# A change to a kernel

A Trainium2 kernel in raw Bass. Each change is traced through the code before it is run; then its result is given, and at the end why.

## The inputs

From the reference program:

~~~python
D_MODEL = 1024
BATCH = 1
SEQ = 512
DEPTH = 1
GLA_HEADS = 4
GLA_DK = 128
GLA_DV = 256
GLA_KW = GLA_HEADS * GLA_DK
GLA_VW = GLA_HEADS * GLA_DV
GATE_RANK = 16
GATE_NORMALIZER = 16.0
GLA_CHUNK = 64
CONV_WIDTH = 1024
CONV_GROUPS = 8
CONV_K = 3
PLE_DIM = 256
EPS = 1e-6
SPLITS = [GLA_KW, GLA_KW, GLA_VW, GLA_VW, GATE_RANK,
          CONV_WIDTH, CONV_WIDTH, CONV_WIDTH, CONV_WIDTH,
          D_MODEL, D_MODEL]
IN_COLS = sum(SPLITS)
MLSTM_HEADS = 4
MLSTM_DH = 128
MLSTM_W = MLSTM_HEADS * MLSTM_DH
MLSTM_CHUNK = 128
CONV_W = 5
N_MGATES = 4 * MLSTM_HEADS
DIFF_HEADS = 4
DIFF_DH = 64
DIFF_DV = 2 * DIFF_DH
DIFF_QK_W = DIFF_HEADS * 2 * DIFF_DH
DIFF_W = DIFF_HEADS * DIFF_DV
Q_BLOCK = 128
OFF_MQ = 0
OFF_MK = OFF_MQ + MLSTM_W
OFF_MV = OFF_MK + MLSTM_W
OFF_MO = OFF_MV + MLSTM_W
OFF_MG = OFF_MO + MLSTM_W
OFF_DQ = OFF_MG + N_MGATES
OFF_DK = OFF_DQ + DIFF_QK_W
OFF_DV = OFF_DK + DIFF_QK_W
OFF_GATE = OFF_DV + DIFF_W
N_BRANCH = 2
N_EXPERTS = 16
def setup_inputs(seed=0):
    out = dict(first_inputs(seed))
    for name, value in second_inputs(seed + 1).items():
        if name != "x":
            out[name + "_2"] = value
    return out
def setup_inputs(seed=0):
    import zlib
    import numpy as np
    out = dict(_drawn_inputs(seed))
    spreads = {}
    factors = {'b_merge': 8.0,
     'b_gk': 8.0,
     'gla_norm_g': 2.814,
     'norm_ple_g': 4.002,
     'norm_mix_g_2': 4.399,
     'conv_b_2': 63.433,
     'mlstm_norm_g_2': 24.998,
     'diff_norm_g_2': 8.0,
     'norm_ffn_g_2': 5.709,
     'norm_f_g_2': 31.003}
    for name, (base, spread) in spreads.items():
        noise = np.random.default_rng([zlib.crc32(name.encode()), seed]).standard_normal(out[name].shape)
        drawn = base * np.exp(spread * noise) if base else spread * noise
        out[name] = __import__('jax').numpy.asarray(drawn.astype(out[name].dtype))
    for name, factor in factors.items():
        out[name] = (out[name] * factor).astype(out[name].dtype)
    return out
~~~

## The kernel

This version passes the check below. Parts that the changes do not touch are left out, as marked.

~~~python
import math
from contextlib import ExitStack
import concourse.bass as bass
from concourse import mybir
F32 = mybir.dt.float32
F32R = mybir.dt.float32r
I32 = mybir.dt.int32
ALU = mybir.AluOpType
ACT = mybir.ActivationFunctionType
AX = mybir.AxisListType.X
P = 128
S = 512
TT = S // P
D = 1024
# ... lines 15 to 27 left out
NH, DDH, DDV = 4, 64, 128
LAM_INIT = 0.8 - 0.6 * math.exp(-0.3 * 0)
NE, CAP, FF = 16, 64, 2048
# ... lines 31 to 76 left out
        self.name, self.i, self.nk, self.bank, self.k0 = name, i, nk, bank, k0
# ... lines 78 to 92 left out
    def columns(name, i, w, off, bank=None):
# ... lines 94 to 100 left out
    def halves(name, w, banks=(None,)):
# ... lines 102 to 172 left out
    when, at = [], -1
# ... lines 174 to 180 left out
        at = max(at, -1 if n < SLOTS else want, free)
# ... lines 182 to 200 left out
class Steps:
    def __init__(self, sem, names, rounds=1):
        self.base = 0
        if isinstance(sem, Steps):
            self.base, sem = sem.base + sem.rounds * len(sem.names), sem.sem
        self.sem, self.names, self.rounds, self.next = sem, list(names), rounds, 0
        self.index = {n: k for k, n in enumerate(self.names)}
        assert len(self.index) == len(self.names)
    def done(self, instruction, name):
        assert self.next < len(self.names) * self.rounds, name
        want = self.names[self.next % len(self.names)]
        assert want == name, (name, want)
        self.next += 1
        instruction.then_inc(self.sem, 1)
    def count(self, name, i=0):
        return self.base + i * len(self.names) + (self.index[name] + 1)
def kernel_program(nc, xT_in, pT_in, table, tri_in, gla_mask_in, rstm_in, negm_in, m01_in, dist_in, tiles_in,
                   wgk_in, gkw_in, mgw_in, selg_in, diff_lam_2, w_router_2, experts_in, norm_f_g_2, x3_store, rows_store, out):
    ctx = ExitStack()
    with ctx:
        base = (nc.sbuf_base + 31) // 32 * 32
        def at(name, shape, kb, dt=F32):
            n = 4
            for d in shape[1:]:
                n *= d
            kb += 16 if kb >= 192 else 0
            assert base + kb * KB + n <= nc.sbuf_usable_end, (name, kb, n)
            return nc.alloc_sbuf_tensor_at(name, shape, dt, offset=base + int(kb * KB))
        def sem(name):
            return ctx.enter_context(nc.semaphore(name))
# ... lines 231 to 294 left out
        dgf = at("dgf", [P, TT, P], 200.5)
        rf = at("rf", [P, S], 202.5)
# ... lines 297 to 338 left out
        ring_a = at("ring_a", [P, RING_A + LATE, FF], 80)
        ring_b = at("ring_b", [P, RING_B, FF], 0)
        x2 = at("x2", [P, TT, D], 64)
# ... lines 342 to 348 stand in the diff
        selm = at("selm", [P, 32], 206.125)
        lg = at("lg", [P, TT, NE], 206.25)
        aff = at("aff", [P, TT, NE], 206.5)
        pos = at("pos", [P, TT, NE], 206.75)
        esm = at("esm", [P, 64], 207)
# ... lines 354 to 372 left out
        pickg = at("pickg", [P, TT, 2, CAP], 197.5)
        hid = at("hid", [P, 2, S], 201.5)
# ... lines 375 to 380 stand in the diff
        ident = at("ident", [P, P], 192)
        ones = at("ones", [P, P], 192.5)
        vec = at("vec", [P, NVEC], 193)
        eps = at("eps", [P, 1], 193.625)
        warm = at("warm", [P, 1], 193.6875)
        gf2 = at("gf2", [P, KD], 193.75)
        sm = at("sm", [P, 64], 194)
        dsm = at("dsm", [P, 64], 194.25)
# ... lines 389 to 394 stand in the diff
        def glog(i):
            return glog_b[:, i, :] if i < 2 else glog_a[:, (0, 4, 5, 1, 2, 3)[i - 2], :]
# ... lines 397 to 409 left out
        set_pool = Steps(sem("constants"), ["eps", "ones", "reset1", "reset"])
        set_act = Steps(sem("setup_act"), ["warm", "root"])
        set_dve = Steps(sem("setup_dve"), ["gf2", "gks", "mgs"])
        u_act = Steps(sem("mix_act"), [f"hi{k}" for k in range(KD)] + [f"sq{k}" for k in range(KD)] + ["root"])
        u_dve = Steps(sem("mix_dve"), [f"lo{k}" for k in range(KD)] + [f"sum{k}" for k in range(5, KD)] + ["sum", "R"])
        u_pool = Steps(sem("mix_pool"), [f"sum{k}" for k in range(1, 4)])
        u_pe = Steps(sem("mix_pe"), ["sum"])
# ... lines 417 to 421 left out
        gk_dve = Steps(sem("gate_dve"), [f"min{h}" for h in range(GH)]
                       + [f"{a}{h}" for h in range(GH) for a in ("sum", "scan")])
# ... lines 424 to 431 left out
        ss_act = Steps(sem("gla_squares"), [f"ss{h}" for h in range(GH)] + ["root"], 4)
        rs_dve = Steps(sem("gla_rstd"), ["rstd"], 4)
# ... lines 434 to 445 left out
        o1_pool = Steps(u_pool, [f"sum{k}" for k in range(1, KD)])
        p_act = Steps(sem("p_act"), ["hi0", "hi1"])
        p_dve = Steps(sem("p_dve"), ["lo0", "lo1"])
        r_one = Steps(sem("ple_sum"), ["sum", "R"])
        pr_act = Steps(sem("ple_root"), ["root"])
        pr_dve = Steps(sem("ple_rstd"), ["rstd", "dg", "R"])
# ... lines 452 to 454 left out
        f_one = Steps(sem("final_sum"), ["sum", "gates", "R"])
        fn_act = Steps(pr_act, ["root"])
        fn_dve = Steps(pr_dve, ["ma", "mb", "v", "rstd", "dg", "R", "gates"])
# ... lines 458 to 470 left out
        r_dve = Steps(gk_dve, ["f", "lf", "bf", "bb", "c", "mf", "mb", "g0", "g1", "l0", "l1", "am",
                                        "mo0", "mo1", "mi", "mi0", "mi1", "s0", "s1", "gm", "mt", "a1", "a2",
                                        "a3", "spd"])
        r_act = Steps(gk_act, ["bias", "abs", "exp", "ln", "sp", "nm", "e1", "e2", "e3", "cols0", "cols1", "spb"])
# ... lines 475 to 492 left out
        f_ag = Steps(o1_dve, [f"ag{m}" for m in range(MH * TT)] + ["rstd"])
        f_act = Steps(dc_act, ["root", "sig"])
# ... lines 495 to 505 left out
        d_a = Steps(l_cs, ["rec", "rl", "p", "a"], 16)
# ... lines 507 to 509 left out
        d_q = Steps(ss_act, ["q0", "q1", "q2", "q3", "root"], 4)
        d_r = Steps(l_arg, ["rstd"], 4)
# ... lines 512 to 520 left out
        s_rw = sem("router_in")
        s_tri = sem("triangle_in")
        s_g = sem("gain_in")
# ... lines 524 to 530 stand in the diff
        s_ring = [sem(f"ring_in{s}") for s in range(RING + EXTRA + 1)]
        s_used = sem("ring_used")
        x_pe = Steps(sem("gather_pe"), ["gather", "xgTa", "xgT"], 16)
        x_act = Steps(sem("gather_act"), ["xga", "xg"], 16)
        x_dve = Steps(sem("gather_dve"), [f"picks{t}" for t in range(TT)] + ["pick", "xea", "xe"], 16)
# ... lines 536 to 548 stand in the diff
            return dsm[:, c:c + width]
        def state_chunks(d):
            return list(range(TT)) if d == 0 else list(range(TT))[::-1]
        def mrow(h, d):
            return 32 * d + h
        def turn(name, i, first, count):
            k = SLOT.get((name, i), -1) - first
            return k if SLOT.get((name, i)) is not None and 0 <= k < count else None
# ... lines 557 to 592 left out
        def _(sp):
# ... lines 594 to 598 left out
            def load_weights(first, last):
                for m in range(first, last):
                    g, n = MOVES[m]
                    if g == ONCE:
                        sp.wait_ge(t_pe.sem, t_pe.count("thrT"))
# ... lines 604 to 646 left out
            for i, row in enumerate((2, 0, 1)):
                stage_done(sp, "out2", 2 * i + 3)
                load_weights(RING_A + row, RING_A + row + 1)
                load_weights(RING_A + row + 3, RING_A + row + 4)
            sp.wait_ge(t_pe.sem, t_pe.count("x3"))
# ... lines 652 to 658 stand in the diff
                sp.dma_start(out[0, t * P:(t + 1) * P, :], fin[:, t, :]).then_inc(s_store[t % 2], 16)
            for t in range(2):
                sp.wait_ge(s_store[t], 32)
        @block.gpsimd
        def _(pool):
            set_pool.done(pool.memset(eps[:, :], EPS), "eps")
# ... lines 665 to 668 left out
            for k in range(1, 4):
                pool.wait_ge(u_act.sem, u_act.count(f"sq{k}"))
                if k > 1:
                    pool.wait_ge(u_pool.sem, u_pool.count(f"sum{k - 1}"))
                a = xsq[:, 0, :] if k == 1 else xacc[:, :]
                u_pool.done(pool.tensor_tensor(xacc[:, :], a, xsq[:, k, :], ALU.add), f"sum{k}")
            for k in range(1, KD):
                pool.wait_ge(o1_act.sem, o1_act.count(f"sq{k}"))
                if k > 1:
                    pool.wait_ge(o1_pool.sem, o1_pool.count(f"sum{k - 1}"))
                a = psq[:, 0, :] if k == 1 else pacc[:, :]
                o1_pool.done(pool.tensor_tensor(pacc[:, :], a, psq[:, k % 2, :], ALU.add), f"sum{k}")
# ... lines 681 to 707 left out
            t_pool.done(pool.memset(rwg[:, :, :], 0.0), "zero")
# ... lines 709 to 715 left out
            t_pool.done(pool.iota(iot[:, :], pattern=[[1, CAP]], base=1, channel_multiplier=0,
                                  allow_small_or_imprecise_dtypes=True), "iota")
# ... lines 718 to 724 stand in the diff
                            f"y{t}")
        @block.scalar
        def _(act):
            act.dma_start(vec[:, :], table[:, P:P + NVEC]).then_inc(s_vec, 16)
            act.dma_start(ident[:, :], table[:, 0:P]).then_inc(s_table, 16)
            act.wait_ge(set_pool.sem, set_pool.count("eps"))
            set_act.done(act.activation(warm[:, :], eps[:, :], ACT.Copy), "warm")
# ... lines 732 to 739 left out
            def evict(gr):
# ... lines 741 to 755 left out
                elif name in ("ga", "gc"):
# ... lines 757 to 759 left out
                    read1(gr, scr[c][:, 0:S], ACT.Sigmoid, bias=vcol("merge", 8 * c + i))
# ... lines 761 to 763 left out
                elif name == "out":
                    read_done(act, "out", i)
                    o1_act.done(act.activation(g_hi[:, i, :], x1[:, i, :], ACT.Copy, scale=vcol("ple", i)), f"hi{i}")
                    if i >= 3:
                        act.wait_ge(o1_pool.sem, o1_pool.count(f"sum{i - 2}"))
# ... lines 769 to 852 left out
            def normed(i):
                act.wait_ge(rs_dve.sem, rs_dve.count("rstd", i))
# ... lines 855 to 875 left out
            def gate_rows():
                act.wait_ge(r_dve.sem, r_dve.count("s1"))
# ... lines 878 to 933 left out
            def biases(h):
# ... lines 935 to 939 left out
                d_al.done(act.activation(alih[:, :], alibi[:, :], ACT.Copy,
                                         scale=-(2.0 ** (-8 * (h + 1) / NH)) * DDH ** 0.5), "al")
            def attention(k):
# ... lines 943 to 954 left out
                if k >= 4 and (k - 4) % TT == TT - 1:
                    h = (k - 4) // TT
                    act.wait_ge(d_r.sem, d_r.count("rstd", h))
                    for c in range(TT):
                        d_od.done(act.activation(od[:, c, :], ps[:, 5 + h % 2, c * P:(c + 1) * P], ACT.Copy,
                                                 scale=dsm[:, 48 + c:49 + c]), f"o{c}")
# ... lines 961 to 973 left out
            def route_square(k):
                if k == 0:
                    act.wait_ge(do_lo.sem, do_lo.count("lo", NH - 1))
                elif k == 4:
                    act.wait_ge(t_pe.sem, t_pe.count("partA"))
                read_done(act, "out2", k)
                t_act.done(act.activation(rsq[:, k % 4, :], xT[:, k, :], ACT.Square), f"sq{k}")
            def chain(name, i):
# ... lines 982 to 999 left out
                elif (name, i) == ("proj", 4):
                    act.wait_ge(r_one.sem, r_one.count("sum"))
# ... lines 1002 to 1052 left out
            for k in range(KD):
                act.wait_ge(s_xk[k // 2], 16)
                u_act.done(act.activation(u_hi[:, k, :], x_in[:, k, :], ACT.Copy, scale=vcol("mix", k)), f"hi{k}")
# ... lines 1056 to 1062 left out
            act.wait_ge(u_pe.sem, u_pe.count("sum"))
            act.wait_ge(set_pool.sem, set_pool.count("eps"))
            u_act.done(act.activation(R[:, :], ps[:, 7, :], ACT.Sqrt, bias=eps[:, :], scale=1.0 / D), "root")
            for gr in STREAM:
# ... lines 1067 to 1079 left out
                    k = gr.i
                    act.wait_ge(s_p, 16)
                    p_act.done(act.activation(pT_hi[:, k, :], pT_raw[:, k, :], ACT.Copy), f"hi{k}")
# ... lines 1083 to 1090 stand in the diff
            for t, b in enumerate((0, 4, 6, 0)):
                act.wait_ge(t_pe.sem, t_pe.count(f"x{t}"))
                t_act.done(act.activation(x2[:, t, :].rearrange("p (d c) -> p d c", d=2), ps[:, b:b + 2, :], ACT.Copy), f"x{t}")
            act.wait_ge(s_tri, 16)
            t_act.done(act.activation(tri_r[:, :], tri_raw[:, :], ACT.Copy), "tri")
            t_act.done(act.activation(ones_r[:, :], ones[:, :], ACT.Copy), "ones")
# ... lines 1097 to 1101 left out
            for e in range(NE - 1):
                used(act, e, 7)
                for q in range(2):
                    e_act.done(act.activation(hid[:, q, :], ps[:, q, :], ACT.Silu), f"s{q}")
                gathered(e + 1)
                act.wait_ge(e_pe.sem, e_pe.count("hT", e))
                e_act.done(act.activation(hidT[:, 0, :, :], ps[:, 6, :], ACT.Copy), "hT0")
                act.wait_ge(e_pe.sem, e_pe.count("place", e))
                e_act.done(act.activation(place[:, :], ps[:, 5, :], ACT.Copy), "place")
                used(act, e, 23)
                e_act.done(act.activation(ye[:, :], ps[:, 4, :], ACT.Copy), "ye")
            used(act, NE - 1, 7)
            for q in range(2):
                last_act.done(act.activation(hid[:, q, :], ps[:, q, :], ACT.Silu), f"s{q}")
            act.dma_start(gbc[:, :], norm_f_g_2.partition_broadcast(P)).then_inc(s_g, 16)
# ... lines 1117 to 1129 stand in the diff
                        z_act.done(act.activation(zsq[:, t, :], acc[:, t, 0:S], ACT.Square, accum_out=esm[:, 16 + t:17 + t]),
                                   f"l{t}")
            act.wait_ge(z_dve.sem, z_dve.count("bias"))
            for t, b in enumerate((6, 7, 0, 1)):
                if t != 2:
                    act.wait_ge(last_pe.sem, last_pe.count(f"r{t}"))
                    half = ps[:, b, :]
                else:
                    act.wait_ge(z_dve.sem, z_dve.count(f"all{t}"))
                    half = acc[:, t, S:D]
                z_act.done(act.activation(zsq[:, TT + t, :], half, ACT.Square, accum_out=esm[:, 24 + t:25 + t]), f"r{t}")
# ... lines 1141 to 1147 stand in the diff
        def _(dve):
            def split1(n):
# ... lines 1150 to 1156 left out
            def low(out, value, high):
                return dve.tensor_tensor(out, value, high.bitcast(F32), ALU.subtract)
            def evict(gr):
# ... lines 1160 to 1189 left out
                elif name == "zc":
# ... lines 1191 to 1197 left out
                    cv_dve.done(low(yc_lo[:, i, :], y[:, 0:S], yc_hi[:, i, :]), "lo")
                    dve.wait_ge(cv_dve.sem, cv_dve.count("lo", i))
                elif name in ("ya", "yc"):
# ... lines 1201 to 1204 left out
                    if c:
# ... lines 1206 to 1209 left out
                        me_dve.done(low(e_lo[:, i, :], scr[3][:, 0:S], e_hi[:, i, :]), "lo")
# ... lines 1211 to 1220 left out
                elif name == "gate":
                    if i == 0:
                        dve.wait_ge(pr_act.sem, pr_act.count("root"))
# ... lines 1224 to 1280 left out
                elif name == "out2":
# ... lines 1282 to 1285 left out
                    if i == KD - 1:
                        dve.wait_ge(t_pe.sem, t_pe.count("partB"))
                        t_dve.done(dve.tensor_copy(lpart[:, :], ps[:, 2, :]), "part")
# ... lines 1289 to 1297 left out
            def log_gates():
# ... lines 1299 to 1302 left out
                for h in range(GH):
# ... lines 1304 to 1306 left out
                    dve.wait_ge(gk_dve.sem, gk_dve.count(f"sum{h}"))
# ... lines 1308 to 1340 left out
                a_dve.done(dve.copy_predicated(scoresT[:, :, :], gla_mask[:, :, :], tiles4(ps[:, 6, :])), "at")
# ... lines 1342 to 1351 left out
            def root(i):
                dve.wait_ge(ss_act.sem, ss_act.count("root", i))
# ... lines 1354 to 1369 left out
            def link(steps, ins, name):
                steps.done(ins, name)
                dve.wait_ge(steps.sem, steps.count(name))
# ... lines 1373 to 1377 left out
            def gate_forget():
                dve.wait_ge(r_act.sem, r_act.count("bias"))
# ... lines 1380 to 1406 left out
                link(r_dve, dve.tensor_tensor(sp_, g_, mi, ALU.add), "s0")
                link(r_dve, dve.tensor_tensor(sp_, sp_, mo, ALU.subtract), "s1")
# ... lines 1409 to 1422 left out
            def final_norm():
                dve.wait_ge(f_one.sem, f_one.count("sum"))
# ... lines 1425 to 1429 left out
                dve.wait_ge(fn_act.sem, fn_act.count("root"))
# ... lines 1431 to 1517 left out
            def mlstm_scale():
                dve.wait_ge(f_act.sem, f_act.count("root"))
# ... lines 1520 to 1545 left out
            def attention(k):
                if k >= 4 and (k - 4) % TT == TT - 1:
                    h = (k - 4) // TT
                    dve.wait_ge(d_q.sem, d_q.count("root", h))
                    d_r.done(dve.reciprocal(dsm[:, 48:52], dsm[:, 44:48]), "rstd")
                if k < ND:
# ... lines 1552 to 1557 left out
                    bias = alih[:, (TT - 1 - q) * P:(TT - 1 - q) * P + S]
# ... lines 1559 to 1563 left out
                if 0 <= k - 1 < ND:
# ... lines 1565 to 1567 left out
                    dve.wait_ge(d_a.sem, d_a.count("rec", n))
# ... lines 1569 to 1583 left out
            def chain(name, i):
# ... lines 1585 to 1633 left out
                elif (name, i) == ("ub", 3):
                    dve.wait_ge(t_pe.sem, t_pe.count("rf"))
                    link(t_dve, dve.tensor_copy(rf[:, :], ps[:, 2, :]), "rf")
# ... lines 1637 to 1653 left out
            def part(k):
# ... lines 1655 to 1673 left out
            for k in range(5, KD):
                dve.wait_ge(u_act.sem, u_act.count(f"sq{k}"))
                if k > 5:
                    dve.wait_ge(u_dve.sem, u_dve.count(f"sum{k - 1}"))
                u_dve.done(dve.tensor_tensor(xsq[:, 4, :], xsq[:, 4, :], xsq[:, k, :], ALU.add), f"sum{k}")
            for n in pre[3:]:
                if n == pre[4]:
                    dve.wait_ge(u_pool.sem, u_pool.count("sum3"))
                    dve.wait_ge(u_dve.sem, u_dve.count(f"sum{KD - 1}"))
                    u_dve.done(dve.tensor_tensor(xacc[:, :], xacc[:, :], xsq[:, 4, :], ALU.add), "sum")
                split1(n)
            dve.wait_ge(s_table, 16)
            dve.wait_ge(u_pe.sem, u_pe.count("sum"))
            dve.wait_ge(u_act.sem, u_act.count("root"))
            u_dve.done(dve.reciprocal(R[:, :], R[:, :]), "R")
            dve.wait_ge(u_dve.sem, u_dve.count("R"))
            for gr in STREAM:
# ... lines 1691 to 1703 left out
                if gr.name in ("q", "k"):
                    k = gr.g
                    part(k)
                    dve.wait_ge(h_act.sem, h_act.count(f"hi{k}"))
                    h_dve.done(low(n_lo[:, k, :], scr[2 + k % 2][:, 0:S], n_hi[:, k, :]), f"lo{k}")
# ... lines 1709 to 1711 left out
                if gr.name == "out" and gr.i < 2:
                    k = gr.i
                    dve.wait_ge(p_act.sem, p_act.count(f"hi{k}"))
                    p_dve.done(low(pT_lo[:, k, :], pT_raw[:, k, :], pT_hi[:, k, :]), f"lo{k}")
                if not early:
                    splits(gr)
                if (gr.name, gr.i) == ("gate", KD - 1):
                    gate_low(KD - 1)
# ... lines 1720 to 1730 stand in the diff
            link(t_dve, dve.tensor_reduce(esm[:, 24:28], lg[:, :, :], AX, ALU.add), "sum")
            link(t_dve, dve.reciprocal(esm[:, 28:32], esm[:, 24:28]), "rec")
            dve.wait_ge(t_pool.sem, t_pool.count("inf"))
            t_dve.done(mul(affp[:, :, :, 0:NE].rearrange("p n h e -> p h n e"), lg[:, :, :].rearrange("p (h n) e -> p h n e", n=2),
                           esm[:, 28:32].rearrange("p (h n) -> p h n", n=2).unsqueeze(3).to_broadcast([P, 2, 2, NE])), "aff")
            t_dve.done(mul(aff[:, :, :], lg[:, :, :], per_token(28)), "affk")
            dve.wait_ge(t_pe.sem, t_pe.count("affT"))
            for n in range(CAP // 8):
                values = aw[:, :] if n else ps[0:64, 2, 0:S // 2]
                eight = top[:, 1 + 8 * n:9 + 8 * n]
                link(t_dve, dve.max(eight, values), f"top{n}")
                if n + 1 < CAP // 8:
                    link(t_dve, dve.match_replace(aw[:, :], eight, values, -1.0), f"rep{n}")
            link(t_dve, dve.tensor_copy(topb[:, :], top[32:64, :]), "topb")
            link(t_dve, dve.tensor_tensor(least[:, :], top[0:NE, :], topb[0:NE, ::-1], ALU.min), "least")
            link(t_dve, dve.tensor_reduce(thr[:, :], least[:, :], AX, ALU.max), "thr")
            dve.wait_ge(t_pe.sem, t_pe.count("thrT"))
            limit = ps[:, 3, 0:NE].unsqueeze(1).to_broadcast([P, TT, NE])
            t_dve.done(dve.tensor_tensor(chosen[:, 0, :, :], aff[:, :, :], limit, ALU.is_gt), "gt")
            t_dve.done(dve.tensor_tensor(chosen[:, 1, :, :], aff[:, :, :], limit, ALU.is_equal), "eq")
            dve.wait_ge(t_dve.sem, t_dve.count("gt"))
            t_dve.done(dve.tensor_reduce(gsum[:, :], chosen[:, 0, :, :].bitcast(F32).rearrange("p t e -> p e t"), AX, ALU.add), "gsum")
            dve.wait_ge(t_pe.sem, t_pe.count("count"))
            link(t_dve, mul(counted[:, :, :, :], chosen[:, :, :, :].bitcast(F32), ps[:, 2, 0:2 * TT * NE].rearrange(
                "p (a t e) -> p a t e", a=2, e=NE)), "counted")
            link(t_dve, dve.tensor_tensor(pos[:, :, :], counted[:, 0, :, :], counted[:, 1, :, :], ALU.add), "pos")
            dve.wait_ge(t_pool.sem, t_pool.count("iota"))
            gain = vec[:, col["ffn"]:col["ffn"] + KD].rearrange("p (h c) -> p c h", h=2).unsqueeze(3).to_broadcast([P, 4, 2, CAP])
            def choose(e):
                at = pos[:, :, e:e + 1].to_broadcast([P, TT, CAP])
                number = iot[:, :].unsqueeze(1).to_broadcast([P, TT, CAP])
                for t in range(TT):
                    x_dve.done(dve.tensor_scalar(picks[:, t, :], iot[:, :], pos[:, t, e:e + 1], esm[:, 8 + t:9 + t],
# ... lines 1764 to 1766 left out
            def entered(e):
                for n, name in enumerate(("xea", "xe")):
# ... lines 1769 to 1772 left out
            def placed(e):
                for t, b in enumerate((6, 4, 2, 6)):
# ... lines 1775 to 1779 left out
            for e in range(NE):
                if e:
                    placed(e - 1)
                    dve.wait_ge(e_pe.sem, e_pe.count("place", e - 1))
                else:
                    used(dve, 0, ONCE)
                weight = aff[:, :, e:e + 1].to_broadcast([P, TT, CAP])
# ... lines 1787 to 1790 left out
                    dve.wait_ge(e_dve.sem, e_dve.count("pg1", e))
                    choose(e + 1)
                if e + 1 < NE:
# ... lines 1794 to 1800 stand in the diff
                    e_dve.done(mul(hid[:, q, :], hid[:, q, :], ps[:, 2 + q, :]), f"hid{q}")
                if e + 1 < NE:
                    dve.wait_ge(e_pe.sem, e_pe.count("hT", e))
                else:
                    dve.wait_ge(last_pe.sem, last_pe.count("hT1"))
# ... lines 1806 to 1811 stand in the diff
            dve.wait_ge(s_g, 16)
# ... lines 1813 to 1818 stand in the diff
                if t == 1:
                    dve.wait_ge(last_pe.sem, last_pe.count("r2"))
                    z_dve.done(dve.tensor_tensor(acc[:, 2, S:D], acc[:, 2, S:D], ps[:, 0, :], ALU.add), "all2")
                dve.wait_ge(z_act.sem, z_act.count(f"root{t}"))
                link(z_dve, dve.reciprocal(esm[:, 32 + t:33 + t], esm[:, 20 + t:21 + t]), f"rstd{t}")
                half = acc[:, t, S:D] if t == 2 else ps[:, b, :]
                z_dve.done(dve.scalar_tensor_tensor(out=fin[:, t, S:D], in0=half, scalar=esm[:, 32 + t:33 + t],
                                                    in1=gbc[:, S:D], op0=ALU.mult, op1=ALU.mult), f"y{t}")
        @block.tensor
        def _(pe):
            def group1(gr):
# ... lines 1830 to 1835 left out
                if (name, i) == ("k", 3):
                    pe.wait_ge(u_act.sem, u_act.count("root"))
# ... lines 1838 to 1853 left out
                if len(gr.tiles) == 4:
                    hi, lo = (n_hi, n_lo) if name == "v" else (h_hi, h_lo)
                    t = i % 4
                    for k in range(KD):
# ... lines 1858 to 1863 left out
                        for m, (lt, rt) in enumerate(((hi, d_hi), (hi, d_lo), (lo, d_hi))):
# ... lines 1865 to 1869 left out
                if name in ("gk", "mg"):
# ... lines 1871 to 1876 left out
                    for k in range(KD):
# ... lines 1878 to 1880 left out
                        mm = pe.matmul(ps[c:c + 32, gr.bank, :], w[:, k, :], x[:, k, :], start=k < 4, stop=k >= 4,
                                       skip_group_check=True)
# ... lines 1883 to 1954 left out
                    pe.wait_ge(a_dve.sem, a_dve.count("at", i - 1))
# ... lines 1956 to 1965 left out
                pe.wait_ge(a_dve.sem, a_dve.count("at", i))
# ... lines 1967 to 1989 left out
                    pe.wait_ge(a_dve.sem, a_dve.count("at", i + 1))
# ... lines 1991 to 2105 left out
            def chain(name, i):
                if (name, i) == ("q", 2):
                    pe.wait_ge(u_dve.sem, u_dve.count("sum"))
# ... lines 2109 to 2121 left out
                elif (name, i) == ("proj", 4):
                    pe.wait_ge(o1_pool.sem, o1_pool.count(f"sum{KD - 1}"))
# ... lines 2124 to 2144 left out
                elif (name, i) == ("ub", 1):
                    pe.wait_ge(t_dve.sem, t_dve.count("dgf"))
# ... lines 2147 to 2159 left out
            def logits_part(rows, name):
# ... lines 2161 to 2164 left out
                for k in rows:
                    pe.wait_ge(t_act.sem, t_act.count(f"sq{k}"))
# ... lines 2167 to 2170 left out
            for gr in STREAM:
                group1(gr)
                chain(gr.name, gr.i)
                if (gr.name, gr.i) == ("out2", 5):
# ... lines 2175 to 2177 left out
                    pe.wait_ge(t_dve.sem, t_dve.count("rwg"))
# ... lines 2179 to 2184 left out
            def by_token(w, part, first):
                for t in range(TT):
                    tok = slice(t * P, (t + 1) * P)
                    mm = pe.matmul(ps[:, 3, t * 32:(t + 1) * 32], part[:, tok], w, start=first and t == 0, stop=True,
                                   skip_group_check=True)
                return mm
            pe.wait_ge(t_dve.sem, t_dve.count("part"))
# ... lines 2192 to 2194 left out
            pe.wait_ge(t_act.sem, t_act.count(f"sq{KD - 1}"))
# ... lines 2196 to 2198 left out
            pe.wait_ge(t_dve.sem, t_dve.count("aff"))
# ... lines 2200 to 2203 left out
            pe.wait_ge(t_act.sem, t_act.count("x0"))
            tokens_first(3, 0)
            pe.wait_ge(t_dve.sem, t_dve.count("thr"))
            t_pe.done(pe.transpose(ps[:, 3, 0:NE], thr[:, 0:1].to_broadcast([NE, P]), ident[0:NE, 0:NE]), "thrT")
            pe.wait_ge(t_act.sem, t_act.count("ones"))
            pe.wait_ge(t_dve.sem, t_dve.count("eq"))
            both = ps[:, 2, 0:2 * TT * NE].rearrange("p (a t e) -> p a t e", a=2, e=NE)
            pe.matmul(both, tri_r[:, :], chosen[:, :, :, :], start=True, stop=False, skip_group_check=True)
            for t in range(TT - 1):
                pe.matmul(both[:, :, t + 1:, :], ones_r[:, :], chosen[:, :, t, :].unsqueeze(2).to_broadcast([P, 2, TT - 1 - t, NE]),
                          start=False, stop=False, skip_group_check=True)
            pe.wait_ge(t_dve.sem, t_dve.count("gsum"))
            t_pe.done(pe.matmul(both[:, 1, :, :], ones[:, :], gsum[:, :].unsqueeze(1).to_broadcast([P, TT, NE]),
                                start=False, stop=True, skip_group_check=True), "count")
            pe.wait_ge(t_act.sem, t_act.count(f"x{TT - 1}"))
            def gather(e):
                if e >= 2:
                    pe.wait_ge(e_dve.sem, e_dve.count("o1", e - 2))
                for t in range(TT):
                    pe.wait_ge(x_dve.sem, x_dve.count(f"picks{t}", e))
                    for d in range(2):
                        mm = pe.matmul(ps[d * CAP:(d + 1) * CAP, 5, :], picks[:, t, :], x2[:, t, d * S:(d + 1) * S],
                                       start=t == 0, stop=t == TT - 1, skip_group_check=True)
# ... lines 2227 to 2242 left out
            def put(e, t, d, bank, start):
                half = slice(d * CAP, (d + 1) * CAP)
                return pe.matmul(ps[:, bank, :], place[half, t * P:(t + 1) * P], ye[half, :], start=start, stop=True,
                                 skip_group_check=True)
            def placed(e):
                pe.wait_ge(e_act.sem, e_act.count("ye", e))
                for t, banks in enumerate(((6, 7), (4, 5), (2, 3), (6, 7))):
                    if t == 3:
                        pe.wait_ge(e_dve.sem, e_dve.count("o0", e))
                    for d in range(2):
                        mm = put(e, t, d, banks[d], True)
                    e_pe.done(mm, f"o{t}")
            def gate_up(e, n):
                m, k = n // KD, n % KD
                chunk(e, n)
                for q in range(2):
                    for half in range(2):
                        mm = pe.matmul(ps[half * CAP:(half + 1) * CAP, 2 * m + q, :], xe[:, k, :],
                                       slot(e, n)[:, (2 * q + half) * S:(2 * q + half + 1) * S],
                                       start=k == 0, stop=k == KD - 1, skip_group_check=True)
                mm.then_inc(s_used, 1)
            def down(e, i):
                n = 16 + i
                chunk(e, n)
                for j in range(2):
                    q, half, c = i // 4, i // 2 % 2, 2 * i % 4 + j
                    for d in range(2):
                        mm = pe.matmul(ps[d * CAP:(d + 1) * CAP, 4, :], hidT[:, q, c, half * CAP:(half + 1) * CAP],
                                       slot(e, n)[:, j * D + d * S:j * D + (d + 1) * S],
                                       start=i == 0 and j == 0, stop=i == 7 and j == 1, skip_group_check=True)
                mm.then_inc(s_used, 1)
            def last_down(i):
                chunk(NE - 1, 16 + i)
                for j in range(4):
                    n, half = i % 4 * 4 + j, j % 2
                    mm = pe.matmul(ps[half * CAP:(half + 1) * CAP, 4 + i // 4, :],
# ... lines 2279 to 2286 stand in the diff
                for j in range(2):
                    k = i % 4 * 2 + j
                    for half in range(2):
                        mm = pe.matmul(ps[half * CAP:(half + 1) * CAP, 2 + i // 4, :], xe[:, k, :],
                                       slot(NE - 1, KD + i)[:, (2 * j + half) * S:(2 * j + half + 1) * S],
                                       start=k == 0, stop=k == KD - 1, skip_group_check=True)
# ... lines 2293 to 2299 left out
            def residual(t, d, bank):
                pe.matmul(ps[:, bank, :], ident[:, :], acc[:, t, d * S:(d + 1) * S], start=True, stop=False, skip_group_check=True)
            gather(0)
            gather_turned(0)
            for e in range(NE - 1):
# ... lines 2305 to 2323 left out
                pe.wait_ge(e_act.sem, e_act.count("hT0", e))
                pe.wait_ge(e_dve.sem, e_dve.count("hT1", e))
                for i in range(8):
                    if i == 6:
                        pe.wait_ge(x_dve.sem, x_dve.count("xe", e + 1))
                        e_pe.done(place_turned(e), "place")
# ... lines 2330 to 2334 left out
            for n in range(1, 2 * KD):
# ... lines 2336 to 2341 left out
                if n == 8:
                    pe.wait_ge(e_dve.sem, e_dve.count("o1", e - 1))
                    last_pe.done(place_turned(e), "place")
# ... lines 2345 to 2348 left out
                elif n == 13:
                    last_pe.done(hidden_turned(e, 2, (0,)), "hT0")
            pe.wait_ge(last_act.sem, last_act.count("hT0"))
            for i in range(8):
                if i == 2:
                    pe.wait_ge(e_dve.sem, e_dve.count("hT1", e))
                last_down(i)
                if i == 0:
# ... lines 2357 to 2372 stand in the diff
    from concourse.bass_utils import run_bass_kernel_spmd
    def columns(w, off, n=P):
        k = w.shape[0] // P
        part = np.zeros((P, KD, P), np.float32)
        part[:, 0:k, 0:n] = w[:, off:off + n].reshape(k, P, n).transpose(1, 0, 2)
        return part.reshape(P, KD * P)
# ... lines 2379 to 2388 left out
    def narrow(w, offsets, n):
        part = np.zeros((P, KD, 32), np.float32)
        for m, off in enumerate(offsets):
            part[:, :, m * n:(m + 1) * n] = w[:, off:off + n].reshape(KD, P, n).transpose(1, 0, 2)
        return part
    def vectors():
# ... lines 2395 to 2399 left out
        for name, n in VEC:
            at = P + COL[name]
            if name == "mgb":
                for m, r in enumerate((0, 32, 64, 96)):
# ... lines 2404 to 2408 left out
    def slot_rows(g):
        e, n = divmod(g, PER)
        if e == NE - 1 and KD <= n < 16:
            q, i = divmod(n - KD, 4)
            part = inputs["w_up_e_2"][0, e, i * 2 * P:(i + 1) * 2 * P, q * D:(q + 1) * D]
            return part.reshape(2, P, D).transpose(1, 0, 2).reshape(P, FF)
        if n < 16:
            return inputs[("w_gate_e_2", "w_up_e_2")[n // 8]][0, e, n % 8 * P:(n % 8 + 1) * P]
        if e == NE - 1:
            d, i = divmod(n - 16, 4)
            part = inputs["w_down_e_2"][0, e, i * S:(i + 1) * S, d * S:(d + 1) * S]
            return part.reshape(4, P, S).transpose(1, 0, 2).reshape(P, FF)
        return inputs["w_down_e_2"][0, e, (n - 16) * 2 * P:(n - 15) * 2 * P].reshape(2, P, D).transpose(1, 0, 2).reshape(P, FF)
# ... lines 2422 to 2472 left out
~~~

## The check

Each version is built for the chip and then run in the instruction-level simulator with its race detector on. The run must end, and the outputs must be finite and agree with the reference within bounds. A version can fail by a data race, a semaphore race, a deadlock, NaN or inf, wrong values, a read of memory that it has not written, or a refusal by the build. The simulator fills memory that was never written with NaN and refuses most reads of bytes that still belong to an earlier tile.

## Change 1, to the kernel above

~~~diff
--- before.py
+++ after.py
@@ -342,7 +342,6 @@
         acc = at("acc", [P, TT, D], 48)
         rsq = at("rsq", [P, 4, S], 194.5)
         lpart = at("lpart", [P, S], 202.5)
-        lraw = at("lraw", [P, TT, 32], 198.5)
         rwg = at("rwg", [P, KD, 32], 204.5)
         rw = at("rw", [P, KD, NE], 205.5)
         one16 = at("one16", [P, 32], 206)
@@ -375,6 +374,10 @@
         hidT = at("hidT", [P, 2, 4, P], 201.5)
         ye = at("ye", [P, S], 199.5)
         place = at("place", [P, S], 197.5)
+        place_hi = at("place_hi", [P, S], 64, F32R)
+        place_lo = at("place_lo", [P, S], 66, F32R)
+        ye_hi = at("ye_hi", [P, 2, S], 68, F32R)
+        ye_lo = at("ye_lo", [P, 2, S], 72, F32R)
         zsq = at("zsq", [P, 2 * TT, S], 32)
         gbc = at("gbc", [P, D], 160)
         fin = at("fin", [P, TT, D], 16)
@@ -389,6 +392,7 @@
         m01 = at("m01", [P, 2, P], 206.6875)
         scr = [at(f"scr{n}", [P, S + 4], 194.5 + 2.03125 * n) for n in range(5)]
         ps = ctx.enter_context(nc.psum_tensor("ps", [P, 8, S], F32))
+        logits = ps[:, 3, 0:TT * 32].rearrange("p (t c) -> p t c", c=32)
         col = COL
         def vcol(name, k=0):
             return vec[:, col[name] + k:col[name] + k + 1]
@@ -524,7 +528,7 @@
         t_pe = Steps(sem("route_pe"), ["rf", "partA", "partB", "logits", "x0", "x1", "affT", "x2", "x3", "thrT", "count"])
         t_act = Steps(sem("route_act"), [f"sq{k}" for k in range(KD)] + ["root", "exp"] + [f"x{t}" for t in range(TT)]
                       + ["tri", "ones"])
-        t_dve = Steps(sem("route_dve"), ["dgf", "rf", "rwg", "part", "raw", "mx", "sub", "rstd", "lg", "sum", "rec", "aff", "affk"]
+        t_dve = Steps(sem("route_dve"), ["dgf", "rf", "rwg", "part", "mx", "sub", "rstd", "lg", "sum", "rec", "aff", "affk"]
                       + [f"{a}{n}" for n in range(CAP // 8) for a in ("top", "rep")][:-1]
                       + ["topb", "least", "thr", "gt", "eq", "gsum", "counted", "pos"])
         t_pool = Steps(sem("route_pool"), ["zero", "zero1", "one", "sel1", "sel2", "sel3", "iota", "pad", "inf"])
@@ -536,13 +540,14 @@
         e_pe = Steps(sem("expert_pe"), ["hT", "place", "o0", "o1", "o2", "o3"], 15)
         e_act = Steps(sem("expert_act"), ["s0", "s1", "hT0", "place", "ye"], 15)
         last_pe = Steps(e_pe, ["place", "hT0", "hT1"] + [f"{a}{t}" for a in "lr" for t in range(TT)])
-        last_act = Steps(e_act, ["s0", "s1", "place", "hT0", "ye0", "ye1"])
+        last_act = Steps(e_act, ["s0", "s1", "place", "place_hi", "hT0", "ye0", "ye1"])
         e_dve = Steps(sem("expert_dve"), ["pg0", "pg1", "hid0", "hid1", "hT1", "o0", "o1", "o2", "o3"], 16)
+        last_dve = Steps(sem("last_dve"), ["place_lo", "ye_lo0", "ye_lo1"])
         z_act = Steps(sem("final_act"), ["warm"] + [f"l{t}" for t in range(TT)]
-                      + [f"{a}{t}" for t in range(TT) for a in ("r", "root")] + ["y2", "y3"])
+                      + [f"{a}{t}" for t in range(TT) for a in ("r", "root")] + ["y3"])
         z_dve = Steps(sem("final_dve"), [f"{a}{t}" for a in ("sum", "g") for t in range(TT)] + ["bias"]
                       + ["rstd0", "y0", "all2", "rstd1", "y1", "rstd2", "y2", "rstd3", "y3"])
-        z_pool = Steps(sem("final_pool"), ["y0", "y1"])
+        z_pool = Steps(sem("final_pool"), ["y0", "y1", "y2"])
         s_store = [sem(f"stored{t}") for t in range(2)]
         def small(n, at, width):
             c = 12 + n % 2 * 12 + at
@@ -652,7 +657,7 @@
             load_weights(RING - LATE, len(MOVES))
             for t in range(TT):
                 sp.wait_ge(z_dve.sem, z_dve.count(f"y{t}"))
-                if t < 2:
+                if t < 3:
                     sp.wait_ge(z_pool.sem, z_pool.count(f"y{t}"))
                 else:
                     sp.wait_ge(z_act.sem, z_act.count(f"y{t}"))
@@ -718,7 +723,7 @@
             pool.wait_ge(t_pe.sem, t_pe.count("logits"))
             t_pool.done(pool.memset(affp[:, :, :, NE:32], 0.0), "pad")
             t_pool.done(pool.memset(top[:, 0:1], BIG), "inf")
-            for t in range(2):
+            for t in range(3):
                 pool.wait_ge(z_dve.sem, z_dve.count(f"rstd{t}"))
                 pool.wait_ge(z_dve.sem, z_dve.count(f"g{t}"))
                 z_pool.done(pool.tensor_tensor(fin[:, t, 0:S], fin[:, t, 0:S], esm[:, 32 + t:33 + t].to_broadcast([P, S]), ALU.mult),
@@ -1083,8 +1088,8 @@
                 chain(gr.name, gr.i)
             act.wait_ge(set_act.sem, set_act.count("warm"))
             set_act.done(act.activation(warm[:, :], eps[:, :], ACT.Sqrt), "root")
-            act.wait_ge(t_dve.sem, t_dve.count("raw"))
-            t_act.done(act.activation(esm[:, 4:8], lraw[:, :, NE], ACT.Sqrt, bias=eps[:, :], scale=1 / D), "root")
+            act.wait_ge(t_pe.sem, t_pe.count("logits"))
+            t_act.done(act.activation(esm[:, 4:8], logits[:, :, NE], ACT.Sqrt, bias=eps[:, :], scale=1 / D), "root")
             act.dma_start(tri_raw[:, :], tri_in[:, :]).then_inc(s_tri, 16)
             act.wait_ge(t_dve.sem, t_dve.count("lg"))
             t_act.done(act.activation(lg[:, :, :], lg[:, :, :], ACT.Exp), "exp")
@@ -1117,13 +1122,14 @@
             z_act.done(act.activation(esm[:, 40:41], eps[:, :], ACT.Sqrt), "warm")
             act.wait_ge(last_pe.sem, last_pe.count("place"))
             last_act.done(act.activation(place[:, :], ps[:, 5, :], ACT.Copy), "place")
+            last_act.done(act.activation(place_hi[:, :], ps[:, 5, :], ACT.Copy), "place_hi")
             act.wait_ge(last_pe.sem, last_pe.count("hT0"))
             last_act.done(act.activation(hidT[:, 0, :, :], ps[:, 2, :], ACT.Copy), "hT0")
             for d in range(2):
                 used(act, NE - 1, 19 + 4 * d)
                 if d:
                     act.wait_ge(last_pe.sem, last_pe.count(f"l{TT - 1}"))
-                last_act.done(act.activation(ye[:, :], ps[:, 4 + d, :], ACT.Copy), f"ye{d}")
+                last_act.done(act.activation(ye_hi[:, d, :], ps[:, 4 + d, :], ACT.Copy), f"ye{d}")
                 if d == 0:
                     for t in range(TT):
                         act.wait_ge(z_dve.sem, z_dve.count(f"sum{t}"))
@@ -1141,7 +1147,7 @@
                 act.wait_ge(z_act.sem, z_act.count(f"r{t}"))
                 z_act.done(act.activation(esm[:, 20 + t:21 + t], esm[:, 24 + t:25 + t], ACT.Sqrt, bias=esm[:, 28 + t:29 + t],
                                           scale=1 / D), f"root{t}")
-            for t in (2, 3):
+            for t in (3,):
                 act.wait_ge(z_dve.sem, z_dve.count(f"rstd{t}"))
                 z_act.done(act.activation(fin[:, t, 0:S], fin[:, t, 0:S], ACT.Copy, scale=esm[:, 32 + t:33 + t]), f"y{t}")
         @block.vector
@@ -1720,11 +1726,10 @@
             def per_token(c):
                 return esm[:, c:c + 4].unsqueeze(2).to_broadcast([P, TT, NE])
             dve.wait_ge(t_pe.sem, t_pe.count("logits"))
-            link(t_dve, dve.tensor_copy(lraw[:, :, :], ps[:, 3, 0:TT * 32].rearrange("p (t c) -> p t c", c=32)), "raw")
-            raw = lraw[:, :, 0:NE]
+            raw = logits[:, :, 0:NE]
+            dve.wait_ge(t_act.sem, t_act.count("root"))
             link(t_dve, dve.tensor_reduce(esm[:, 12:16], raw, AX, ALU.max), "mx")
             link(t_dve, dve.tensor_tensor(lg[:, :, :], raw, per_token(12), ALU.subtract), "sub")
-            dve.wait_ge(t_act.sem, t_act.count("root"))
             link(t_dve, dve.reciprocal(esm[:, 8:12], esm[:, 4:8]), "rstd")
             link(t_dve, mul(lg[:, :, :], lg[:, :, :], per_token(8)), "lg")
             dve.wait_ge(t_act.sem, t_act.count("exp"))
@@ -1794,7 +1799,8 @@
                     used(dve, e, 15)
                     dve.wait_ge(e_act.sem, e_act.count("s1", e))
                 else:
-                    dve.wait_ge(last_act.sem, last_act.count("s1"))
+                    dve.wait_ge(last_act.sem, last_act.count("place_hi"))
+                    last_dve.done(low(place_lo[:, :], place[:, :], place_hi[:, :]), "place_lo")
                 for q in range(2):
                     if e + 1 == NE:
                         used(dve, e, 11 + 4 * q)
@@ -1806,6 +1812,8 @@
                 e_dve.done(dve.tensor_copy(hidT[:, 1, :, :], tiles4(ps[:, 7 if e + 1 < NE else 3, :])), "hT1")
                 if e + 1 < NE:
                     entered(e + 1)
+            dve.wait_ge(last_act.sem, last_act.count("ye0"))
+            last_dve.done(low(ye_lo[:, 0, :], ps[:, 4, :], ye_hi[:, 0, :]), "ye_lo0")
             for t, b in enumerate((2, 3, 2, 3)):
                 dve.wait_ge(last_pe.sem, last_pe.count(f"l{t}"))
                 z_dve.done(dve.tensor_tensor(acc[:, t, 0:S], acc[:, t, 0:S], ps[:, b, :], ALU.add), f"sum{t}")
@@ -1813,6 +1821,8 @@
             for t in range(TT):
                 dve.wait_ge(z_dve.sem, z_dve.count(f"sum{t}"))
                 z_dve.done(mul(fin[:, t, 0:S], acc[:, t, 0:S], gbc[:, 0:S]), f"g{t}")
+            dve.wait_ge(last_act.sem, last_act.count("ye1"))
+            last_dve.done(low(ye_lo[:, 1, :], ps[:, 5, :], ye_hi[:, 1, :]), "ye_lo1")
             dve.wait_ge(z_act.sem, z_act.count(f"l{TT - 1}"))
             z_dve.done(dve.tensor_scalar(esm[:, 28:32], esm[:, 16:20], 1 / D, EPS, ALU.mult, ALU.add), "bias")
             for t, b in enumerate((6, 7, 0, 1)):
@@ -2279,8 +2289,13 @@
                                    hidT[:, n // 8, n % 4, n // 4 % 2 * CAP:(n // 4 % 2 + 1) * CAP],
                                    slot(NE - 1, 16 + i)[:, j * S:(j + 1) * S], start=n < 2, stop=n >= 14, skip_group_check=True)
                 mm.then_inc(s_used, 1)
-            def last_put(t, bank, start):
-                return pe.matmul(ps[:, bank, :], place[:, t * P:(t + 1) * P], ye[:, :], start=start, stop=True,
+            def high_puts(d, tokens, banks, kept):
+                for t, bank in zip(tokens, banks):
+                    for part in (place_hi, place_lo):
+                        pe.matmul(ps[:, bank, :], part[:, t * P:(t + 1) * P], ye_hi[:, d, :], start=bank not in kept and part is place_hi,
+                                  stop=False, skip_group_check=True)
+            def low_put(d, t, bank):
+                return pe.matmul(ps[:, bank, :], place_hi[:, t * P:(t + 1) * P], ye_lo[:, d, :], start=False, stop=True,
                                  skip_group_check=True)
             def last_up(i):
                 chunk(NE - 1, KD + i)
@@ -2357,16 +2372,25 @@
                     last_pe.done(hidden_turned(e, 2, (1,)), "hT1")
                 elif i == 4:
                     pe.wait_ge(last_act.sem, last_act.count("ye0"))
-                    last_pe.done(last_put(0, 2, True), "l0")
-                    last_pe.done(last_put(1, 3, True), "l1")
+                    pe.wait_ge(last_dve.sem, last_dve.count("place_lo"))
+                    high_puts(0, (0, 1), (2, 3), ())
+                    pe.wait_ge(last_dve.sem, last_dve.count("ye_lo0"))
+                    for t in range(2):
+                        last_pe.done(low_put(0, t, 2 + t), f"l{t}")
                 elif i == 5:
                     for t in (2, 3):
                         pe.wait_ge(z_dve.sem, z_dve.count(f"sum{t - 2}"))
-                        last_pe.done(last_put(t, t, True), f"l{t}")
+                        high_puts(0, (t,), (t,), ())
+                        last_pe.done(low_put(0, t, t), f"l{t}")
             residual(3, 1, 1)
             pe.wait_ge(last_act.sem, last_act.count("ye1"))
-            for t, b in enumerate((6, 7, 0, 1)):
-                last_pe.done(last_put(t, b, t == 2), f"r{t}")
+            banks = (6, 7, 0, 1)
+            for t in (0, 2):
+                high_puts(1, (t, t + 1), banks[t:t + 2], (6, 7, 1))
+                if t == 0:
+                    pe.wait_ge(last_dve.sem, last_dve.count("ye_lo1"))
+                for u in (t, t + 1):
+                    last_pe.done(low_put(1, u, banks[u]), f"r{u}")
 def kernel(**inputs):
     import numpy as np
     import concourse.bacc as bacc
~~~

### Trace

1. Hunks in order.
- `lraw` (198.5) goes.
- New F32R buffers: `place_hi` 64, `place_lo` 66, `ye_hi` 68 (two halves), `ye_lo` 72 (two halves).
- `logits` is a view of PSUM bank 3, columns 0..127.
- `t_dve` loses "raw". `last_act` gains "place_hi". New `last_dve` has three steps. `z_act` loses "y2" and `z_pool` gains it.
- The SP store waits and the Pool loop go to `t < 3` and `range(3)`.
- ACT "root" now waits for `t_pe` "logits" and reads bank 3.
- ACT makes `place_hi` from bank 5 and `ye_hi[:, d, :]` from bank 4 + d. ACT's y loop is only t = 3.
- DVE reads bank 3 directly after "root", then makes `place_lo`, `ye_lo0` and `ye_lo1`.
- PE's `last_put` becomes `high_puts` plus `low_put`.

2. Bank 3 has two reading engines. ACT waits for "logits", then reads `logits[:, :, NE]`. DVE waits for "logits" and then `t_act` "root" before "mx" and "sub". ACT's read is therefore complete before DVE's first. No ACT/DVE collision exists, even though both only read. PE's next printed write to bank 3 is "thrT", behind `t_dve.count("thr")`, which follows "sub". `x0` and `x1` use banks 0, 1, 4 and 5, and x2 uses 6 and 7. Nothing collides.

3. Does ACT lose an ordering by not waiting for "raw"? It writes `esm[:, 4:8]` at about 207.016, inside the bytes of `m01` (206.6875 to 207.6875), an earlier buffer. PE waits for `t_dve.count("part")` and `sq7` before "logits", so every DVE instruction up to "part" is complete by then. The same chain covers the DMA into `tri_raw`, whose address and DVE's few lines after "part" are left out. The printed `exp` still waits for "lg". No printed access is exposed.

4. Operands of the new reads: ACT reads four elements at step 32 from PSUM in fp32, which is element-aligned. The DVE reduce and subtract have one PSUM input each, the other being `esm`. The Trainium skill (PSUM page) allows at most one PSUM tensor input on VectorE, and this holds. `sub` writes `lg`, whose first reader is "lg" after a link.

5. Space at 64: `x2` is [P, 4, 1024] fp32, 16 KiB, spanning 64..80. The new buffers take 64..66, 66..68, 68..72 and 72..76. `acc` ends at 64 and `ring_a` begins at 80. Does anything still read `x2`? Its last reader is `gather(15)`, on PE within the e = 14 trip. The first new write is ACT `place_hi` after `last_pe` "place" at n == 8 of expert 15, later in PE's order. The tensor page of the Trainium skill says matmuls complete in program order, so the gather is finished. Whether an EXTRA ring slot lives there is in left-out lines; the printed ring tensors do not reach it.

6. `place_hi` and bank 5. ACT copies bank 5 twice, "place" then "place_hi". PE next writes bank 5 in `last_down(4)`; before `last_down(0)` it waits for `last_act.count("hT0")`, now index 5 of 7, after "place_hi". The write is held. `place` shares 197.5 with `pickg`; PE read `pickg` for the "place" step already, and DVE writes no further gate picks after expert 15.

7. `place_lo`: DVE waits for "place_hi", which covers both `place` and `place_hi` bytes since the increment of the second follows the first on ACT. It also implies "s1", so the later `hid` multiplications keep their dependency. Could it deadlock? "place_hi" needs PE's n == 8, which needs `o1` of expert 14 (DVE, earlier in `placed`) and the gate picks (also earlier). PE's "hT0" at n == 13, which depends on `hid0`, comes after n == 8. ACT's path to "place" is s0, s1, the gain DMA and the warm-up, none waiting on DVE's `hid`. The order is acyclic.

8. First half of the tail. `last_down` i = 0..3 fills bank 4; after the move at i = 3, ACT's `used(…, 19)` passes and "ye0" is written. DVE, after "hT1", waits for "ye0" and subtracts `ye_hi[:, 0, :]` from bank 4. ACT has left bank 4, and PE is at bank 5 with i = 4. PE then waits for ye0, place_lo (1) and ye_lo0 (2). For bank 2: `place_hi` start=True, `place_lo` start=False, then `low_put` start=False. Bank 3 is the same. At i = 5, t = 2 waits for sum0 and rewrites bank 2, and t = 3 waits for sum1 and rewrites bank 3. Sums 0 and 1 come after `ye_lo0` on DVE and need only l0 and l1, already issued. No cycle.

9. Banks 2 and 3 at l0: ACT read bank 2 for hT0 before ye0, and DVE read bank 3 for hT1, which PE awaits at i == 2. Both are clear before the start=True puts.

10. Second half. ACT's "ye1" needs used 23 and l3; before it ACT squares the four left halves, needing sum3, which DVE does before its "ye1" wait. DVE does g0..g3 (waiting for `s_g`), then waits for "ye1", subtracts from bank 5, then waits for `l3` of `z_act` and makes "bias". ACT has already issued l3 before ye1, so no circular wait arises. ACT waits for "bias" only after ye1. PE waits for ye1, issues highs to 6 and 7, waits for ye_lo1 (3), then issues r0 and r1; next come highs to 0 and 1, then r2 and r3.

11. Accumulation flags for this half: kept is (6, 7, 1). Banks 6, 7 and 1 hold residuals and take start=False for all three matmuls; bank 0 gets start=True on `place_hi`, and DVE adds `acc` through "all2". The slices `banks[0:2]` = (6, 7) and `banks[2:4]` = (0, 1) match. Four different banks keep groups separate, so `first_mm` clearing bank 0 touches no other group.

12. Values: (place_hi + place_lo)·ye_hi + place_hi·ye_lo omits only lo·lo, tiny against the bounds. Both operands of each matmul are F32R, written as F32R by ACT or DVE; `low` reads the high part bitcast to F32, with at most one PSUM input. The fp32 residual followed by F32R terms writes one fp32 bank; the "count" group mixes the same two kinds. Both SBUF inputs of `place_lo` start in quadrant 0.

13. Final scaling: Pool t = 2 waits for rstd2 and g2, and writes `fin[:, 2, 0:S]`. Pool touches SBUF only. SP waits for `z_pool` y2 and `z_act` y3 for t = 3. ACT emits y3 after root3, matching the shortened list. DVE's y2 writes the other half of `fin`. `Steps.done` names match everywhere printed, and each `last_dve` step is issued by DVE alone in list order.

14. Weighing: no printed fault is found. The riskiest new access is `place_hi` and its neighbours over `x2`, closed by `act.wait_ge(last_pe.sem, last_pe.count("place"))`, which follows the last gather on PE. The residual doubt is unseen uses of 64..76 and the `tri_raw` DMA. The forecast is that this version passes.

Verdict before the run: it passes the check (chance of passing: 82 in 100).

### Result

The version passed the check. It also gave the right result on a Trainium2 chip.

## Why change 1 passed

A near version failed with a data race:

~~~text
PsumBankConflict: PSUM bank conflict (core 0): Activation READ(ps) and the earlier DVE READ(ps) both use PSUM bank 3, partitions 0-31, and nothing orders them: the earlier instruction is DVE instruction #908 and engine Activation is only synchronized with DVE instructions through #907.
Prior Instruction I-4287 : DVE TensorReduce wait:S[route_pe]>=4 out=[dt.float32@esm_170_set+12:[[64, 128], [1, 4]]] in=[dt.float32@ps_set+1536:[[4096, 128], [32, 4], [1, 16]]] op=AluOpType.max axis=AxisListType.X  update:S[route_dve]++1
[cut]
~~~

From that version to this one:

~~~diff
--- before.py
+++ after.py
@@ -1728,7 +1728,7 @@
             dve.wait_ge(t_pe.sem, t_pe.count("logits"))
             raw = logits[:, :, 0:NE]
+            dve.wait_ge(t_act.sem, t_act.count("root"))
             link(t_dve, dve.tensor_reduce(esm[:, 12:16], raw, AX, ALU.max), "mx")
             link(t_dve, dve.tensor_tensor(lg[:, :, :], raw, per_token(12), ALU.subtract), "sub")
-            dve.wait_ge(t_act.sem, t_act.count("root"))
             link(t_dve, dve.reciprocal(esm[:, 8:12], esm[:, 4:8]), "rstd")
             link(t_dve, mul(lg[:, :, :], lg[:, :, :], per_token(8)), "lg")
~~~

The easiest place to break is PSUM bank 3 once `lraw` is gone. Before the change, only DVE's "raw" copy touched the logits in PSUM, and ACT's root read the SBUF copy after `t_dve.count("raw")`. Now ACT reads `logits[:, :, NE]` and DVE reduces `logits[:, :, 0:NE]`. Both waits on `t_pe.count("logits")` can pass together.

The line that holds is `dve.wait_ge(t_act.sem, t_act.count("root"))`, now placed before "mx". ACT's increment is attached to its read, so DVE starts on the bank only after that read completes. ACT's root itself waits only for PE here, so the moved wait closes no cycle.

In the near version that wait stood after "sub". The message names DVE #908, the max `TensorReduce` over `ps`, against an Activation read of bank 3, partitions 0-31, with ACT synchronized only through DVE #907. The Activation is likely the root, since the message does not print it.

The deciding rule is on the PSUM skill page and in the message: two engines may not use one bank and quadrant at once, two reads and disjoint columns included. The page says that on trn2 this raises `PSUM_COLLISION` and colliding readers mostly get wrong data. The near version on a chip: not run.

The trace in hindsight. The forecast was right. Step 2 decided it: it named both readers of bank 3 and closed the pair with DVE's wait for "root" before "mx" and "sub", the exact line that the near version moves. Step 5 placed `gather(15)` in the e = 14 trip, and steps 3 and 7 ordered "logits" and "hT0", partly on left-out lines. The simulator pass settles the trace's doubts about unseen ring use of 64..76 and about the `tri_raw` DMA for the checker; the chip run gave the right result but does not by itself prove an order.

To carry over. When a change removes an SBUF copy and lets two engines read the PSUM result directly, check that one engine's first read waits for the other's read to complete, even if both only read and their columns differ.
